# A change to a kernel

A Trainium2 kernel in Tile. Each change is traced through the code before it is run; then its result is given, and at the end why.

## The inputs

From the reference program:

~~~python
D_MODEL = 1024
BATCH = 1
SEQ = 256
DEPTH = 2
N_EVEN = (DEPTH + 1) // 2
N_ODD = DEPTH // 2
EPS = 1e-6
CONF_WIDTH = D_MODEL // 2
CONF_KERNEL = 31
LRU_WIDTH = D_MODEL // 2
LRU_HEADS = 8
LRU_HEAD_DIM = LRU_WIDTH // LRU_HEADS
LRU_CONV = 4
LRU_C = 8.0
AB_IN = 2 * CONF_WIDTH + 2 * LRU_WIDTH
AB_OUT = CONF_WIDTH + LRU_WIDTH
ML_HEADS = 8
ML_V_DIM = D_MODEL
ML_HEAD_V = ML_V_DIM // ML_HEADS
ML_HEAD_QK = ML_HEAD_V // 2
ML_QK_DIM = ML_HEADS * ML_HEAD_QK
ML_CHUNK = 64
ML_IN = 2 * ML_QK_DIM + 2 * ML_V_DIM + 2 * ML_HEADS
D_FF = int(math.ceil(8 * D_MODEL / 3 / 256)) * 256
GRID_W = 64
CTX_LEN = 256
N_Q_HEADS = 8
N_KV_HEADS = 2
GQA_GROUP = N_Q_HEADS // N_KV_HEADS
HEAD_DIM = 64
WINDOW = 128
ATT_BLOCK = 128
ROPE_BASE = 10000.0
Q_DIM = N_Q_HEADS * HEAD_DIM
KV_DIM = N_KV_HEADS * HEAD_DIM
SG_GROUPS = 8
SG_HEAD = 64
SG_WIDTH = SG_GROUPS * SG_HEAD
SG_CHUNK = 128
EVEN_IN = Q_DIM + 2 * KV_DIM + 2 * SG_WIDTH
EVEN_MIX = Q_DIM + SG_WIDTH
CONV_WIDTH = D_MODEL
def setup_inputs(seed=0):
    out = dict(first_inputs(seed))
    for name, value in second_inputs(seed + 1).items():
        if name != "x":
            out[name + "_2"] = value
    return out
def setup_inputs(seed=0):
    import zlib
    import numpy as np
    out = dict(_drawn_inputs(seed))
    spreads = {}
    factors = {'lru_b_a': 8.0,
     'lru_b_x': 8.0,
     'ctx_2': 6.314,
     'c_ctx_2': 2.826,
     'b_ada_2': 2.928,
     'g_norm2_2': 3.016,
     'attn_sink_2': 8.0,
     'g_sgu_2': 6.092,
     'b_spatial_2': 6.629,
     'b_router_group_2': 8.0,
     'b_router_expert_2': 8.0}
    for name, (base, spread) in spreads.items():
        noise = np.random.default_rng([zlib.crc32(name.encode()), seed]).standard_normal(out[name].shape)
        drawn = base * np.exp(spread * noise) if base else spread * noise
        out[name] = __import__('jax').numpy.asarray(drawn.astype(out[name].dtype))
    for name, factor in factors.items():
        out[name] = (out[name] * factor).astype(out[name].dtype)
    return out
~~~

## The kernel

This version passes the check below. Parts that the changes do not touch are left out, as marked.

~~~python
from contextlib import ExitStack, contextmanager
import numpy as np
import concourse.bass as bass
import concourse.tile as tile
from concourse import mybir
from concourse._compat import with_exitstack
from concourse.bass import ds
F32 = mybir.dt.float32
F32R = mybir.dt.float32r
U32 = mybir.dt.uint32
AF = mybir.ActivationFunctionType
ALU = mybir.AluOpType
AX = mybir.AxisListType
PSUM = bass.MemoryType.PSUM
S = 256
D = 1024
# ... lines 17 to 19 left out
SLOT = 64
# ... lines 21 to 24 left out
LAST = 4
# ... lines 26 to 32 left out
NSPL = 4
KMID = 25
KEND = 28
ADAN = 10
ADA1 = 20
ADA3 = 44
PROV = 5
NPD = 7
# ... lines 41 to 48 stand in the diff
    a = w.reshape(8, 128, f // 128, 128).transpose(2, 1, 0, 3)
    return [a[i].reshape(128, 1024) for i in range(f // 128)]
def krows(w):
    return [w[i * 128:(i + 1) * 128] for i in range(w.shape[0] // 128)]
def halves(w):
    r = []
    for h in range(2):
        for i in range(0, w.shape[0], 256):
            a = w[i:i + 256, 512 * h:512 * h + 512]
            r.append(a.reshape(2, 128, 512).transpose(1, 0, 2).reshape(128, 1024))
    return r
PCOLS = {}
# ... lines 61 to 71 left out
for _name, _w in [
    ("ident", 128), ("tri", 128), ("iota", 65),
    ("mlmask", 256), ("ma", 128), ("mb", 128), ("rc", 256), ("rs", 256), ("perm", 128),
# ... lines 75 to 77 left out
NCST = _n
BROW = {"post_mix0": 0, "post_ffn0": 1, "post_mix1": 2, "post_ffn1": 3, "ml_vb": 4, "ml_ob": 5,
        "head_g": 6, "g_final": 7, "g_sgu": 8, "c": 9, "cctx": 10, "rb": 11}
def consts():
    f = np.float32
    c = np.zeros((128, NCST), f)
# ... lines 84 to 99 left out
    put("rs", np.tile(np.sin(ang.astype(np.float64)), (2, 1)))
# ... lines 101 to 109 left out
def host_layout(inp):
# ... lines 111 to 125 left out
    for b, taps in TAPS:
        d = np.zeros((128, 8, 128), f)
        for j, k in enumerate(taps):
            d[i, j, i] = g["conf_conv_w"][0, k, 128 * b:128 * b + 128]
        st.append(d.reshape(128, 1024))
        if b == 3 and taps[0] == 0:
            st.append(np.concatenate([bd(g["lru_w_a"]), bd(g["lru_w_x"])], axis=1))
# ... lines 133 to 152 left out
    st.append(np.zeros((128, 1024), f))
# ... lines 154 to 220 left out
class K:
    def __init__(self, ctx, tc, A, out):
        self.ctx, self.tc, self.A, self.out = ctx, tc, A, out
        nc = self.nc = tc.nc
        self.const = ctx.enter_context(tc.tile_pool(name="const", bufs=1))
        self.sm = ctx.enter_context(tc.tile_pool(name="sm", bufs=4))
# ... lines 227 to 233 left out
        self.n_cst = CST["mlmask"][0]
# ... lines 235 to 241 left out
        self.slots, self.held, self.sps = [], [], []
# ... lines 243 to 251 left out
    def banks(self, **n):
        with ExitStack() as es:
            for name, k in n.items():
                setattr(self, name, es.enter_context(self.tc.tile_pool(name=name, bufs=k, space=PSUM)))
            yield
# ... lines 257 to 262 left out
    def ring(self, es, n, side=None):
        self.n_pool += 1
        pool = es.enter_context(self.tc.tile_pool(name=f"ring{self.n_pool}", bufs=n, **({"side": side} if side else {})))
        self.slots = [pool] * n + self.slots
        es.callback(lambda: setattr(self, "slots", [p for p in self.slots if p is not pool]))
    def hold(self, es, n):
        old, self.slots = self.slots, []
        if n:
            self.ring(es, n, "right")
        self.held, self.slots = self.held + self.slots, old
    def slot(self, slots=None):
        slots = self.slots if slots is None else slots
        pool = slots.pop(0)
        slots.append(pool)
        return pool.tile([128, WT], F32, name="w")
    def cs(self, name):
        o, w = CST[name]
        if o >= self.n_cst:
            o -= self.n_cst
            return self.cst2[:, o:o + w]
# ... lines 283 to 286 left out
    def brow(self, name, n=D):
        t = self.brp.tile([128, D], F32, name="brow")
        i = BROW[name]
        self.nc.scalar.dma_start(t[:, :n], self.A["brow"][i:i + 1, :n].to_broadcast([128, n]))
# ... lines 291 to 293 left out
    def raw_w(self):
        i = self.n_w
        self.n_w += 1
        if i % 2 == 0:
            self.cur_w = self.slot()
            self.last_w = self.nc.sync.dma_start(self.cur_w, self.A["wst"][i // 2])
        return self.cur_w[:, (i % 2) * 1024:(i % 2) * 1024 + 1024]
    def split(self, w):
        n = w.shape[-1]
        sp = self.sps.pop(0)
        self.sps.append(sp)
# ... lines 305 to 308 left out
        with ExitStack() as es:
            if 0 <= self.fine < FINE - EARLY:
                for i in self.gates:
                    es.enter_context(self.tc.issue_after(i.ins))
            self.split_parts(hi, lo, w, n, step)
        return hi, lo
    def split_parts(self, hi, lo, w, n, step):
        for i in range(0, n, step):
            c = slice(i, i + step)
            self.nc.scalar.activation(hi[:, c], w[:, c], AF.Copy)
            self.nc.vector.tensor_sub(lo[:, c], w[:, c], hi[:, c].bitcast(F32))
    def split_to(self, hi, lo, v, eng=None):
        if eng == "v":
            self.nc.vector.tensor_copy(hi, v)
        else:
            self.nc.scalar.activation(hi, v, AF.Copy)
        return self.nc.vector.tensor_sub(lo, v, hi.bitcast(F32))
    def mm(self, *a, **k):
        self.nc.tensor.matmul(*a, **k)
    def bank(self):
        return self.ps.tile([128, 512], F32, name="ps")
    def ws(self, xT, w=None, bank=None):
# ... lines 331 to 333 left out
        o = (bank or self.bank)()[:, :S]
        xh, xl = xT
        for k in range(8):
            self.mm(o, hi[:, k], xh[:, k], start=(k == 0), stop=False)
            self.mm(o, hi[:, k], xl[:, k], start=False, stop=False)
            self.mm(o, lo[:, k], xh[:, k], start=False, stop=(k == 7))
        return o
    def acc4(self):
        return [[self.pa.tile([128, 512], F32, name="pa") for _ in range(2)] for _ in range(2)]
# ... lines 343 to 347 left out
    def ts(self, acc, y, first, last):
        ps = self.passes(y)
        for t in range(2):
            self.ts_t(acc, ps, t, first, last)
    def ts_t(self, acc, ps, t, first, last):
        c = slice(t * 128, t * 128 + 128)
        for i, (lhs, rhs) in enumerate(ps):
            for h in range(2):
                self.mm(acc[t][h], lhs[:, c], rhs[:, h * 512:h * 512 + 512], start=first and i == 0,
                        stop=last and i == len(ps) - 1)
    def acc2(self):
        return [self.pa.tile([128, 512], F32, name="pa") for _ in range(2)]
    def half(self, xT, acc=None):
        acc = acc or self.acc2()
# ... lines 362 to 366 left out
    def half_t(self, acc, xT, w, kp, t):
        c = slice(t * 128, t * 128 + 128)
        for i in range(2):
            k = 2 * kp + i
            rh, rl = (v[:, 512 * i:512 * i + 512] for v in w)
            self.mm(acc, xT[0][:, k, c], rh, start=(k == 0), stop=False)
            self.mm(acc, xT[0][:, k, c], rl, start=False, stop=False)
            self.mm(acc, xT[1][:, k, c], rh, start=False, stop=(k == 7))
    def norm_half(self, acc, *args, **kw):
        ws = []
        def between(*xT):
            for kp in range(4):
                ws.append(self.next_w())
# ... lines 380 to 384 left out
    def ts_last(self, acc, ys, finish, first=False):
        ps = [self.passes(y) for y in ys]
        n = len(ys) - 1
        for t in range(2):
            for i, p in enumerate(ps):
                self.ts_t(acc, p, t, first and i == 0, i == n)
            finish(t)
    def rstd(self, ss, n, w=1):
        nc = self.nc
        ms = self.sm.tile([128, 16], F32, name="ms")
        nc.vector.tensor_scalar(ms[:, :w], ss, 1.0 / n, EPS, op0=ALU.mult, op1=ALU.add)
        rs = self.sm.tile([128, 16], F32, name="rs")
        nc.gpsimd.tensor_tensor(rs[:, :w], ms[:, :w], self.mhalf[:, :w], op=ALU.pow)
        return rs[:, :w]
    def sumsq(self, v):
        j = self.wk.tile([128, 512], mybir.dt.bfloat16, name="junk", bufs=2)
# ... lines 401 to 413 stand in the diff
        nc = self.nc
        ms = self.sm.tile([128, 1], F32, name="ms2")
        nc.vector.tensor_scalar(ms, ss[:, 0:1], ss[:, 1:2], EPS, op0=ALU.add, op1=ALU.add)
        rs = self.sm.tile([128, 1], F32, name="rs2")
        self.last_pow = nc.gpsimd.tensor_tensor(rs, ms, self.mhalf[:, 0:1], op=ALU.pow)
        return rs
    def xhalf(self, x, t):
        return [x[:, t, 0:512], x[:, t, 512:1024]]
    def xn(self):
        return self.xnp.tile([128, 2, D], F32, name="xn")
    def hi_lo(self, pool):
        return [pool.tile([128, 8, S], F32R, name=n) for n in ("xTh", "xTl")]
    def norm_T(self, x, xn, gcol, shcol=None, xT=None, banks=None, rs=None, between=None):
# ... lines 427 to 429 left out
        banks = banks or [self.pa.tile([128, 512], F32, name="pa") for _ in range(4)]
        def evict(k, c):
            o = 256 * (k % 2)
            p = banks[k // 2][:, o + c.start:o + c.stop]
            if shcol is None:
                i = nc.scalar.activation(hi[:, k, c], p, AF.Copy, scale=gcol(k))
                j = nc.vector.scalar_tensor_tensor(lo[:, k, c], p, gcol(k), hi[:, k, c].bitcast(F32),
                                                   op0=ALU.mult, op1=ALU.subtract)
            else:
                v = self.wk.tile([128, S], F32, name="hm")[:, c]
# ... lines 440 to 442 left out
        for t in range(2):
            c = slice(128 * t, 128 * t + 128)
            r = rs[t] if rs else self.rstd2(self.meansq(self.xhalf(x, t)))
            with ExitStack() as es:
                if between and t == 0:
                    es.enter_context(self.ahead())
                nc.vector.tensor_scalar(xn[:, t], x[:, t], r, None, op0=ALU.mult)
                for k in range(8):
                    o = 256 * (k % 2) + 128 * t
                    nc.tensor.transpose(banks[k // 2][:, o:o + 128], xn[:, t, k * 128:k * 128 + 128], self.ident)
# ... lines 453 to 469 left out
    def post(self, acc, g):
        nc = self.nc
        self.xrs, self.early = [None, None], None
        def finish(t):
            ss = self.meansq(acc[t])
            tmp = self.wk.tile([128, 2, 512], F32, name="ptmp", bufs=self.n_tmp)
            for h in range(2):
                nc.vector.tensor_mul(tmp[:, h], acc[t][h], g[:, 512 * h:512 * h + 512])
            rs = self.rstd2(ss)
            self.add_x(t, tmp, rs)
        return finish
    def add_x(self, t, tmp, rs=None):
        nc = self.nc
        ss = self.sm.tile([128, 2], F32, name="xss")
        for h in range(2):
            x = self.x[:, t, 512 * h:512 * h + 512]
            if rs is None:
# ... lines 487 to 493 stand in the diff
        if name in self.taps:
            self.nc.sync.dma_start(self.taps[name], ap)
def phase_ab(self):
    nc, tc = self.nc, self.tc
    with ExitStack() as es:
        es.enter_context(self.banks(ps=4, pa=4))
        p = es.enter_context(tc.tile_pool(name="ab", bufs=1))
        w2 = es.enter_context(tc.tile_pool(name="ab2", bufs=2))
# ... lines 502 to 504 left out
        o, _ = PCOLS["lam"]
# ... lines 506 to 515 left out
        xT = self.norm_T(self.x, self.xn(), lambda k: self.pcol("g_mix", k))
# ... lines 517 to 527 left out
        for c in range(4):
            pr = self.ws(xT)
            nc.scalar.activation(rec[:, c, 4:], pr, AF.Identity, bias=self.pcol("ab_b", 12 + c))
# ... lines 531 to 534 left out
        pz = [self.bank() if n < 31 else None for n in n_dve]
        def conv_pe(taps):
            for c, ks in taps:
                d = self.raw_w().rearrange("p (k c) -> p k c", k=8)
                for j, k in enumerate(ks):
                    self.mm(pz[c][:, :S], d[:, j], y[:, c, 2 + k:2 + k + S], start=(k == n_dve[c]), stop=(k == 30))
# ... lines 541 to 545 left out
        for c in range(4):
# ... lines 547 to 551 left out
            for j, dst, b in ((0, r, "lru_ba"), (1, ii, "lru_bx")):
                ps = self.ps.tile([128, 512], F32, name="ps")
                self.mm(ps[:, :S], lrug[:, j, c], xr[:, c], start=True, stop=True)
# ... lines 555 to 575 left out
        for k in range(1, 31):
            for c in dv:
                if k < n_dve[c]:
                    with ExitStack() as order:
                        if k >= KMID:
                            order.enter_context(tc.issue_after(mid.ins))
                        if k >= KEND:
                            order.enter_context(tc.issue_after(end.ins))
# ... lines 584 to 591 left out
        ps = self.ps.tile([128, 512], F32, name="ps")
        for c in range(4):
            self.mm(ps[:, :S], ob, z[:, c], start=(c == 0), stop=(c == 3))
# ... lines 595 to 598 left out
        pv = self.bank()
        for t in range(2):
            for c in range(4):
                self.mm(pv[:, t:t + 1], sq[:, c, 128 * t:128 * t + 128], ones, start=(c == 0), stop=(c == 3))
# ... lines 603 to 606 left out
        ps = self.bank()
        for t in range(2):
            self.mm(ps[:, 128 * t:128 * t + 128], sd[:, t:t + 1].to_broadcast([128, 128]), self.ident,
                    start=True, stop=True)
        for c in range(4):
            nc.vector.tensor_mul(z[:, c], z[:, c], ps[:, :S])
            nc.scalar.activation(z[:, c], z[:, c], AF.Silu, scale=self.pcol("cln_g", c), bias=self.pcol("cln_b", c))
        self.cond()
        acc = self.acc4()
        yh, yl = xT
        ys = [(h[:, c],) for c in range(4)] + [(z[:, c],) for c in range(4 - NSPL)]
# ... lines 618 to 638 left out
def phase_ffn(self, l, tiles):
    nc, tc = self.nc, self.tc
    with ExitStack() as es:
        es.enter_context(self.banks(pa=4, ps=4))
        p = es.enter_context(tc.tile_pool(name="ffn", bufs=1))
        adap = es.enter_context(tc.tile_pool(name="adap", bufs=1))
        w2 = es.enter_context(tc.tile_pool(name="ffn2", bufs=3))
        gpost = self.brow(f"post_ffn{l}")
        xT = self.norm_T(self.x, self.xn(), lambda k: self.pcol("g_ffn", 8 * l + k), rs=self.xrs)
        acc = self.acc4()
# ... lines 649 to 667 left out
        for c in range(0, NC, 2):
            ys = gate_up(c)
# ... lines 670 to 677 left out
        ys = (before[1] + prev[1])[4 - LAST:]
# ... lines 679 to 684 left out
def phase_ml(self):
    nc, tc = self.nc, self.tc
    with ExitStack() as es:
        first = es.enter_context(ExitStack())
        first.enter_context(self.banks(ps=4, pn=2, pa=2))
        w2 = es.enter_context(tc.tile_pool(name="ml2", bufs=2))
# ... lines 691 to 693 left out
        acc = [self.bank() for _ in range(2)]
# ... lines 695 to 709 left out
        o_, _ = PCOLS["ml_gb"]
# ... lines 711 to 719 left out
        o2, _ = PCOLS["ml_qkb"]
# ... lines 721 to 744 left out
        ps = self.ps.tile([128, 512], F32, name="ps")
# ... lines 746 to 752 left out
        ss = p.tile([128, 2, 8], F32, name="hss")
        f = p.tile([128, 2, 8], F32, name="f")
        mask = self.cs("mlmask")
        def norms(c):
# ... lines 757 to 763 left out
            rs = self.rstd(sm[:, 2].rearrange("p t h -> p (t h)"), 128, 8).rearrange("p (t h) -> p t h", t=2)
# ... lines 765 to 800 left out
        es.enter_context(self.banks(ps=4, pa=4))
        yh, yl = xT
        acc = self.acc4()
# ... lines 804 to 820 left out
        ps = self.ps.tile([128, 512], F32, name="ps")
# ... lines 822 to 832 left out
def ada(self, p, tiles, n=3):
    nc = self.nc
    o = PCOLS["bada"][0]
    with self.background():
        cb = self.cb
        for i in tiles:
# ... lines 839 to 841 left out
            ctx = l == 0 and i < 16
# ... lines 843 to 855 left out
def gain(self, gname, l, sc):
    o, _ = PCOLS[gname]
# ... lines 858 to 862 left out
        ps = self.ps.tile([128, 512], F32, name="ps")
# ... lines 864 to 868 left out
def kv(self, xT, off, rope, w2, parts="kv"):
    nc, kc, vc = self.nc, self.kc, self.vc
    if "k" in parts:
        ps = self.ws(xT)
# ... lines 873 to 880 left out
    if "v" in parts:
        ps = self.ws(xT)
        t = w2.tile([128, S], F32, name="vt")
        nc.scalar.activation(t, ps, AF.Copy)
        pt = self.bank()
# ... lines 886 to 888 left out
def ctx_setup(self, pool):
    nc = self.nc
    self.kvp = pool
    self.cst2 = pool.tile([128, NCST - self.n_cst], F32, name="cst2")
    nc.sync.dma_start(self.cst2, self.A["cst"][:, self.n_cst:])
    self.cb = pool.tile([128, 2, D], F32, name="cb")
    self.kc = pool.tile([128, 2, 2 * S], F32, name="kc")
# ... lines 896 to 903 left out
def ctx_norm(self, cp, cx):
# ... lines 905 to 907 left out
    o, _ = PCOLS["g_n1"]
    nc.vector.scalar_tensor_tensor(G, self.adax[:, 8:16], 1.0, self.pc[:, o:o + 8], op0=ALU.add, op1=ALU.mult)
    return self.norm_T(cx, cx, lambda k: G[:, k:k + 1], lambda k: self.adax[:, k:k + 1], xT=self.hi_lo(cp),
                       banks=[self.bank() for _ in range(4)])
def phase_even(self, tail):
    nc, tc = self.nc, self.tc
    yh, yl = self.xT
    if 1:
        with ExitStack() as es:
            es.enter_context(self.banks(ps=4, tp=1, pv=1, pa=2))
            w2 = es.enter_context(tc.tile_pool(name="ev2", bufs=2))
            p = es.enter_context(tc.tile_pool(name="ev", bufs=1))
            self.even_body(p, w2, yh, yl)
        tail()
        with self.banks(ps=4, pa=4):
            g1 = self.brp.tile([128, D], F32, name="brow")
            self.bcast_cols(self.adacol(0, "g1"), g1)
            self.moe_setup(0, self.mset)
            acc = self.acc4()
            order = (4, 5, 6, 7, 0, 1, 2, 3)
            for j, k in enumerate(order[:8 - LAST]):
# ... lines 929 to 931 left out
def even_body(self, p, w2, yh, yl):
    nc = self.nc
    wsp = self.wk.tile([128, 2, 512], F32, name="ptmp", bufs=self.n_tmp).rearrange("p a (h i) -> p (a h) i", h=4)
    nc.scalar.dma_start(wsp, self.A["wsp"].rearrange("p (h i) -> p h i", h=8))
    gsgu = self.brow("g_sgu", 512)
    nsink = p.tile([128, 8], F32, name="nsink")
    o, _ = PCOLS["sink"]
# ... lines 939 to 941 left out
    acc = [self.bank() for _ in range(2)]
    xT = self.norm_half(acc, self.x, self.xn(), lambda k: G1[:, k:k + 1], lambda k: sh[:, k:k + 1],
                        xT=self.hi_lo(p), rs=self.xrs,
                        banks=[self.pa.tile([128, 512], F32, name="pa"), self.pa.tile([128, 512], F32, name="pa"),
                               self.tp.tile([128, 512], F32, name="tp"), self.pv.tile([128, 512], F32, name="pv")])
    for i in range(ADA3, 48):
        for a in range(2):
            w = p.tile([128, D], F32, name="wa")
            nc.sync.dma_start(w, self.A["wada"][i][:, D * a:D * a + D])
            self.ada_col(w, 1, 2 * i - 48 + a, False, None)
    uz = self.xn().rearrange("p t (a d) -> p (t a) d", a=2)
    ug, z = uz[:, 0:2], uz[:, 2:4]
    for t in range(2):
# ... lines 955 to 958 left out
        rs = self.rstd(self.sumsq(z[:, t]), 512)
        nc.vector.scalar_tensor_tensor(z[:, t], z[:, t], rs, gsgu[:, :512], op0=ALU.mult, op1=ALU.mult)
    self.kv(xT, S, True, w2)
    qr = self.wk.tile([128, 2, 512], F32, name="ptmp", bufs=self.n_tmp).rearrange("p a (c s) -> p (a c) s", c=2)
# ... lines 963 to 969 left out
    acc = self.half(xT)
    for t in range(2):
        nc.scalar.activation(ug[:, t], acc[t], AF.Gelu)
    o, _ = PCOLS["bsp"]
    for hh in range(2):
        ps = self.bank()
        for i in range(4):
            h = 4 * hh + i
            self.mm(ps[:, 128 * i:128 * i + 128], wsp[:, h], z[:, :, 64 * h:64 * h + 64], start=True, stop=True)
        for i in range(4):
            h = 4 * hh + i
# ... lines 981 to 984 left out
def attend(self, q, c, mc, mk, nsink, w2, oh, ol):
# ... lines 986 to 989 left out
    for g in range(2):
        ps = self.bank()
        self.mm(ps, q, self.kc[:, g], start=True, stop=False)
        self.mm(ps[:, mc], self.ident, mk, start=False, stop=True)
# ... lines 994 to 1004 left out
    PT = w2.tile([128, 2, 4, 128], F32, name="PT")
    for g in range(2):
        pt = self.tp.tile([128, 512], F32, name="tp")
        for kb in range(4):
            nc.tensor.transpose(pt[:, 128 * kb:128 * kb + 128], P[:, g, 128 * kb:128 * kb + 128], self.ident)
        if g:
            nc.vector.tensor_copy(PT[:, g], pt.rearrange("p (k q) -> p k q", k=4))
        else:
            nc.scalar.activation(PT[:, g], pt.rearrange("p (k q) -> p k q", k=4), AF.Copy)
    po = self.pv.tile([128, 512], F32, name="pv")
    for kb in range(4):
        for g in range(2):
            r = slice(64 * g, 64 * g + 64)
            self.mm(po[r, 0:128], self.vc[:, kb, r], PT[:, g, kb], start=(kb == 0), stop=(kb == 3),
                    tile_position=(0, 64 * g))
    nc.scalar.activation(oh, po[:, 0:128], AF.Copy)
    nc.vector.tensor_sub(ol, po[:, 0:128], oh.bitcast(F32))
def gated_add(self, acc, g):
    nc = self.nc
    self.xrs, self.early = [None, None], None
    def finish(t):
        tmp = self.wk.tile([128, 2, 512], F32, name="ptmp", bufs=self.n_tmp)
        for h in range(2):
            nc.vector.tensor_mul(tmp[:, h], acc[t][h], g[:, 512 * h:512 * h + 512])
        self.add_x(t, tmp)
    return finish
def rope(self, ps, out, pool):
    nc = self.nc
    t = pool.tile([128, S], F32, name="rt")
    nc.scalar.activation(t, ps, AF.Copy)
    pp = self.ps.tile([128, 512], F32, name="ps")
    self.mm(pp[:, :S], self.cs("perm"), t, start=True, stop=True)
    u = pool.tile([128, S], F32, name="ru")
    nc.vector.tensor_mul(u, pp[:, :S], self.cs("rs"))
    nc.vector.tensor_mul(out, t, self.cs("rc"))
    nc.vector.tensor_add(out, out, u)
def phase_odd(self, tail):
# ... lines 1042 to 1048 stand in the diff
        G1 = self.gain("g_n1", 1, self.adacol(1, "sc1"))
        sh = self.adacol(1, "sh1")
        xT = self.norm_T(self.x, p.tile([128, 2, D], F32, name="yh"), lambda k: G1[:, k:k + 1], lambda k: sh[:, k:k + 1],
                         xT=self.hi_lo(q), rs=self.xrs)
        ring = q.tile([128, 2, S + 2], F32, name="yc")
        nc.vector.memset(ring[:, :, 0:1], 0.0)
# ... lines 1055 to 1057 left out
        for c in range(8):
            cg = self.ws(xT)
            t = cgv[:, c % 2, 0]
            nc.scalar.activation(t, cg, AF.Copy)
# ... lines 1062 to 1074 left out
        g1 = p.tile([128, D], F32, name="g1")
        self.bcast_cols(self.adacol(1, "g1"), g1)
        self.moe_setup(1, self.mset)
        acc = self.acc4()
# ... lines 1079 to 1085 left out
def moe_setup(self, l, p):
    nc = self.nc
    G2 = p.tile([128, 8], F32, name="G2")
    o, _ = PCOLS["g_n2"]
# ... lines 1090 to 1093 left out
    nc.sync.dma_start(wr, self.A["wr"][l].rearrange("p (k e) -> p k e", k=8))
    rb = p.tile([128, 36], F32, name="rb")
    i = BROW["rb"]
    nc.sync.dma_start(rb, self.A["brow"][i:i + 1, 64 * l:64 * l + 36].to_broadcast([128, 36]))
    big = self.kvp.tile([128, 2, D], F32, name="cb")
    wrG = big[:, 0].rearrange("p (k e) -> p k e", k=8)
    nc.gpsimd.memset(wrG, 0.0)
    ps = self.bank()
    for k in range(8):
        nc.vector.tensor_scalar(wrG[:, k, 0:36], wr[:, k], G2[:, k:k + 1], None, op0=ALU.mult)
        self.mm(ps[:, 0:36], sh[:, k:k + 1].to_broadcast([128, 128]), wr[:, k], start=(k == 0), stop=(k == 7))
# ... lines 1105 to 1112 stand in the diff
    L = p.tile([128, 2, 36], F32, name="L")
    for t in range(2):
        raw = p.tile([128, D], F32, name="XT", bufs=2)
        for h in range(2):
            ps = self.bank()
            for k in range(4):
                c = 512 * h + 128 * k
                nc.tensor.transpose(ps[:, 128 * k:128 * k + 128], self.x[:, t, c:c + 128], self.ident)
            if t == 0:
                nc.scalar.activation(raw[:, 512 * h:512 * h + 512], ps, AF.Copy)
            else:
                nc.vector.tensor_copy(raw[:, 512 * h:512 * h + 512], ps)
        pl = self.pa.tile([128, 512], F32, name="pa")
        for k in range(8):
            self.mm(pl[:, 0:128], raw[:, 128 * k:128 * k + 128], wrG[:, k], start=(k == 0), stop=(k == 7))
        nc.vector.scalar_tensor_tensor(L[:, t], pl[:, 0:36], rs[t], rb, op0=ALU.mult, op1=ALU.add)
    x0 = p.tile([128, 2, D], F32, name="x0")
    for t in range(2):
        nc.scalar.activation(x0[:, t], self.x[:, t], AF.Copy)
# ... lines 1132 to 1147 left out
    em = p.tile([128, 2, 32], F32, name="em")
    nc.vector.tensor_add(em.rearrange("p t (g e) -> p t g e", g=4), el.rearrange("p t (g e) -> p t g e", g=4),
# ... lines 1150 to 1152 left out
    for t in range(2):
        nc.vector.max(top[:, t], em[:, t])
        nc.vector.max_index(ti[:, t], top[:, t], em[:, t])
# ... lines 1156 to 1158 left out
    A = p.tile([128, 2, 32], F32, name="As")
    for t in range(2):
        nc.vector.tensor_scalar(A0[:, t], i32, tf[:, t, 0:1], None, op0=ALU.is_equal)
    for t in range(2):
        nc.vector.scalar_tensor_tensor(A[:, t], i32, tf[:, t, 1:2], A0[:, t], op0=ALU.is_equal, op1=ALU.add)
    tri = self.cs("tri")
    pos = p.tile([128, 2, 32], F32, name="pos")
    pp = [self.ps.tile([128, 512], F32, name="ps") for _ in range(2)]
    self.mm(pp[0][:, 0:32], tri, A[:, 0], start=True, stop=True)
    self.mm(pp[1][:, 0:32], one.to_broadcast([128, 128]), A[:, 0], start=True, stop=False)
    self.mm(pp[1][:, 0:32], tri, A[:, 1], start=False, stop=True)
    for t in range(2):
        nc.vector.scalar_tensor_tensor(pos[:, t], pp[t][:, 0:32], 1.0, A[:, t], op0=ALU.add, op1=ALU.mult)
    W = p.tile([128, 2, 32], F32, name="Wt")
    fl = p.tile([1, 1], I32, name="flag")
    with self.background():
# ... lines 1175 to 1179 left out
        nc.scalar.activation(d, d, AF.Exp)
        nc.vector.tensor_scalar(w0, d, 1.0, None, op0=ALU.add)
        nc.vector.tensor_mul(w0, w0, gs)
        nc.vector.reciprocal(w0, w0)
        nc.vector.tensor_mul(w1, w0, d)
        for t in range(2):
# ... lines 1186 to 1225 stand in the diff
            for nm in ("wg", "wu"):
                ps = [self.ps.tile([128, 512], F32, name="ps") for _ in range(2)]
                for q in range(4):
                    w = p.tile([128, 2, 512], F32, name="XT", bufs=2)
                    nc.sync.dma_start(w, self.A[nm][l, ds(e, 1), 256 * q:256 * q + 256].rearrange(
                        "o (k p) f -> p (o k) f", p=128))
                    for t in range(2):
                        for k in range(2):
                            j = 2 * q + k
# ... lines 1235 to 1243 stand in the diff
                for k in range(4):
                    nc.tensor.transpose(pt[:, 128 * k:128 * k + 128], hid[:, 128 * k:128 * k + 128], self.ident)
                nc.scalar.activation(hT[t], pt.rearrange("p (k s) -> p k s", k=4), AF.Copy)
            acc = self.acc4()
            for q in range(4):
                w = p.tile([128, 1024], F32, name="XT", bufs=2)
                nc.sync.dma_start(w, self.A["wd"][l, ds(e, 1), 128 * q:128 * q + 128].rearrange("o p f -> p (o f)"))
                for t in range(2):
                    for h in range(2):
                        self.mm(acc[t][h], hT[t][:, q], w[:, 512 * h:512 * h + 512], start=(q == 0), stop=(q == 3))
# ... lines 1254 to 1260 stand in the diff
    pr, r = divmod(i, 12)
    m, r = divmod(r, 4)
    e, q = 2 * pr + r % 2, r // 2
    w = self.slot(slots)
    if m < 2:
        src = self.A[("wg", "wu")[m]][l, e, 512 * q:512 * q + 512]
    else:
        src = self.A["wd"][l, e, 256 * q:256 * q + 256]
# ... lines 1269 to 1271 left out
def prefetch(self, l, n, slots=None):
    for _ in range(n):
        self.ready.append(self.load_expert(l, self.n_load, slots))
        self.n_load += 1
def expert_pair(self, l):
    while len(self.ready) < 4:
        self.prefetch(l, 1)
    w, self.ready = self.ready[:4], self.ready[4:]
    return [w[0::2], w[1::2]]
# ... lines 1281 to 1304 stand in the diff
                                            op0=ALU.is_equal, op1=ALU.mult)
            with self.background() if pr == 0 else ExitStack():
                for t in range(2):
                    for e in range(2):
                        j = 2 * pr + e
                        nc.vector.tensor_scalar(Pw[:, t, e], iota, pos[:, t, j:j + 1], W[:, t, j:j + 1],
                                                op0=ALU.is_equal, op1=ALU.mult)
            XT = p.tile([128, 8, 2 * SLOT], F32, name="XT", bufs=2)
# ... lines 1313 to 1319 stand in the diff
                        for k in range(4 * q, 4 * q + 4):
                            o = ps[:, 128 * (k % 4):128 * (k % 4) + 128]
                            for t in range(2):
                                self.mm(o, x0[:, t, 128 * k:128 * k + 128], P[:, t],
                                        start=(t == 0), stop=(t == 1))
                            if k % 2:
                                nc.scalar.activation(XT[:, k], o, AF.Identity, scale=G2[:, k:k + 1],
                                                     bias=sh[:, k:k + 1])
                            else:
                                nc.vector.tensor_scalar(XT[:, k], o, G2[:, k:k + 1], sh[:, k:k + 1],
                                                        op0=ALU.mult, op1=ALU.add)
                    for k in range(4 * q, 4 * q + 4):
                        for j in range(2):
# ... lines 1333 to 1345 stand in the diff
            for k in range(4):
                for h in range(2):
                    for j in range(2):
                        o = 1024 * (k % 2) + 512 * h
# ... lines 1350 to 1398 stand in the diff
def kernel_body(ctx: ExitStack, tc: tile.TileContext, A, out: bass.AP):
    k = K(ctx, tc, A, out)
    k.ada_setup()
    k.ring(ctx, R1)
    with ExitStack() as right:
        with ExitStack() as first:
            k.n_tmp = 2
            k.wk = first.enter_context(tc.tile_pool(name="wk", bufs=2))
            k.brp = first.enter_context(tc.tile_pool(name="brp", bufs=2))
            k.xT = k.hi_lo(first.enter_context(tc.tile_pool(name="xT", bufs=1)))
            k.splitting(first, SPA)
            more = first.enter_context(ExitStack())
            k.splitting(more, SPB)
            k.xnp = more.enter_context(tc.tile_pool(name="xn", bufs=1))
            k.ctx_setup(ctx.enter_context(tc.tile_pool(name="kvp", bufs=1, side="right")))
# ... lines 1414 to 1418 left out
            def tail():
                more.close()
                k.mset = right.enter_context(tc.tile_pool(name="mset", bufs=1, side="right"))
# ... lines 1422 to 1424 left out
                k.prefetch(0, R2A, k.held[R2Z:])
            k.phase_even(tail)
            k.prefetch(0, R1)
        k.hold(right, R2B)
        k.prefetch(0, R2B, k.held[-R2B:])
# ... lines 1430 to 1436 stand in the diff
            k.splitting(es, SPO)
            k.phase_odd(lambda: k.hold(right, R2D))
        k.prefetch(1, NPD)
        k.prefetch(1, R2D, k.held[:])
        k.prefetch(1, R1 + R2Z + R2A + R2B - NPD)
        k.slots += k.held
        k.phase_moe(1)
_OUT = ((1, S, D), "float32")
def kernel(**inputs):
# ... lines 1446 to 1448 left out
    arrays, A = {}, {}
    for name, a in host_layout(inputs).items():
        arrays[f"in_{name}_dram"] = a
        A[name] = nc.dram_tensor(f"in_{name}_dram", a.shape, mybir.dt.from_np(a.dtype), kind="ExternalInput").ap()
    out = nc.dram_tensor("out_0_dram", _OUT[0], mybir.dt.from_np(np.dtype(_OUT[1])), kind="ExternalOutput").ap()
    with tile.TileContext(nc) as tc:
        kernel_body(tc, A, out[0])
    r = _run(nc, [arrays], core_ids=[0])
    return r.results[0]["out_0_dram"]
~~~

## The check

Each version is built for the chip and then run in the instruction-level simulator with its race detector on. The run must end, and the outputs must be finite and agree with the reference within bounds. A version can fail by a data race, a semaphore race, a deadlock, NaN or inf, wrong values, a read of memory that it has not written, or a refusal by the build. The simulator fills memory that was never written with NaN and refuses most reads of bytes that still belong to an earlier tile. Tile gives a tile its slot at its first write; tiles of one tag take their slots in the order in which the code first writes them, while other ready work may be reordered; a deadlock over slots is found when the kernel is built. The race detector takes semaphore waits and drains, with what follows from them, as order. Queue order serves between TensorE's matmuls and transposes, except in the row-tile case below; on another engine it does not order a compute instruction's write after an earlier compute instruction's read, whatever the distance. It also counts as data races, when nothing orders them, two engines on one PSUM bank and 32-partition quadrant, reads included; two matmuls from different row tiles of one tiling mode into one bank and quadrant; and two Pool instructions in which different Q7 cores both read or both write the same 16 partitions, the cores being counted from each operand's start partition. A wait on an engine's compute instruction covers its earlier compute instructions. Most reads of SBUF or PSUM bytes last written under another tensor's name are refused, padding included.

## Change 1, to the kernel above

~~~diff
--- before.py
+++ after.py
@@ -41,8 +41,9 @@
 R2Z = 2
 R2A = 7
 R2B = 1
-R2C = 4
+R2C = 6
 R2D = 2
+BK = dict(pa=2, gu=2, ps=4)
 TAPS = [(3, range(i, min(i + 8, 31))) for i in range(0, 31, 8)] + [(2, range(i, i + 8)) for i in range(31 - 8 * NTAP, 31, 8)]
 def chunks(w):
     f = w.shape[1]
@@ -401,13 +402,13 @@
         ss = self.sm.tile([128, 2], F32, name="ss")
         self.nc.scalar.activation(j[:, :v.shape[-1]], v, AF.Square, accum_out=ss[:, 0:1])
         return ss[:, 0:1]
-    def meansq(self, hs, ss=None):
+    def meansq(self, hs, ss=None, junk=None):
         if ss is None:
             ss = self.sm.tile([128, 2], F32, name="ss")
         for h, v in enumerate(hs):
             if v is None:
                 continue
-            j = self.wk.tile([128, 512], mybir.dt.bfloat16, name="junk", bufs=2)
+            j = self.wk.tile([128, 512], mybir.dt.bfloat16, name="junk", bufs=2) if junk is None else junk
             self.nc.scalar.activation(j, v, AF.Square, scale=1.0 / 32, accum_out=ss[:, h:h + 1])
         return ss
     def rstd2(self, ss):
@@ -487,7 +488,7 @@
                 nc.vector.tensor_add(x, x, tmp[:, h])
             else:
                 nc.vector.scalar_tensor_tensor(x, tmp[:, h], rs, x, op0=ALU.mult, op1=ALU.add)
-            self.meansq([x, None] if h == 0 else [None, x], ss)
+            self.meansq([x, None] if h == 0 else [None, x], ss, tmp[:, h])
         self.xrs[t] = self.rstd2(ss)
         self.early = self.early or self.tc.cur_priority
     def tap(self, name, ap):
@@ -1042,7 +1043,7 @@
     nc, tc = self.nc, self.tc
     with ExitStack() as es:
         es.enter_context(self.banks(pa=4, ps=4))
-        p = es.enter_context(tc.tile_pool(name="od", bufs=1))
+        p = self.wk = es.enter_context(tc.tile_pool(name="od", bufs=1))
         inp = es.enter_context(ExitStack())
         q = inp.enter_context(tc.tile_pool(name="odi", bufs=1))
         cgv = self.kvp.tile([128, 2, 2 * S], F32, name="kc").rearrange("p i (j s) -> p i j s", j=2)
@@ -1105,8 +1106,9 @@
     nc.vector.tensor_add(rb, rb, ps[:, 0:36])
     g2 = big[:, 1]
     self.bcast_cols(self.adacol(l, "g2"), g2)
+    self.tmp = big[:, 0].rearrange("p (h d) -> p h d", h=2)
     self.router = G2, sh, wrG, rb, g2
-def route(self, l, p, w2):
+def route(self, l, p):
     nc, tc = self.nc, self.tc
     G2, sh, wrG, rb, _ = self.router
     rs = self.xrs
@@ -1186,40 +1188,38 @@
             nc.vector.scalar_tensor_tensor(W[:, t], i32, tf[:, t, 1:2], w1[:, t:t + 1].to_broadcast([128, 32]),
                                            op0=ALU.is_equal, op1=ALU.mult)
             nc.vector.scalar_tensor_tensor(W[:, t], A0[:, t], w0[:, t:t + 1], W[:, t], op0=ALU.mult, op1=ALU.add)
-        mx = w2.tile([128, 1], F32, name="mx")
+        mx = p.tile([128, 1], F32, name="mx")
         nc.vector.tensor_reduce(mx, pos, axis=AX.XY, op=ALU.max)
         pm = self.ps.tile([128, 512], F32, name="ps")
         nc.tensor.transpose(pm[0:1, 0:128], mx, self.ident)
-        m1 = w2.tile([1, 1], F32, name="m1")
+        m1 = p.tile([1, 1], F32, name="m1")
         nc.vector.tensor_reduce(m1, pm[0:1, 0:128], axis=AX.X, op=ALU.max)
         nc.vector.tensor_scalar(fl, m1, float(SLOT) + 0.5, None, op0=ALU.is_ge)
     return x0, rs, pos, W, fl
-def overflow(self, l, p, w2, x0, rs, pos, W, fl, hids, hTs):
+def overflow(self, l, p, x0, rs, pos, W, fl, y, hh, Ps):
     nc, tc = self.nc, self.tc
     G2, sh, _, _, g2 = self.router
     flag = nc.values_load(fl, min_val=0, max_val=1, skip_runtime_bounds_check_because="a comparison's result")
     with tc.If(flag):
-        wv = p.tile([128, 2, 32], F32, name="wov")
+        wv = p.tile([128, 2, 32], F32, name="em")
         nc.vector.tensor_scalar(wv, pos, float(SLOT) + 0.5, None, op0=ALU.is_ge)
         nc.vector.tensor_mul(wv, wv, W)
-        h2 = []
-        for h in range(2):
-            hk = w2.tile([128, 4, S], F32, name="y")
+        h2 = [y.rearrange("p (k s) -> p k s", k=4), self.tmp.rearrange("p h (k s) -> p (h k) s", k=2)]
+        for h, hk in enumerate(h2):
             for k in range(4):
                 c = 512 * h + 128 * k
-                xn = w2.tile([128, 2, 128], F32, name="PTm")
+                xn = p.tile([128, 2, 128], F32, name="PTm")
                 ps = self.bank()
                 for t in range(2):
                     nc.vector.tensor_scalar(xn[:, t], x0[:, t, c:c + 128], rs[t], None, op0=ALU.mult)
                     nc.tensor.transpose(ps[:, 128 * t:128 * t + 128], xn[:, t], self.ident)
                 j = 4 * h + k
                 nc.scalar.activation(hk[:, k], ps[:, :S], AF.Identity, scale=G2[:, j:j + 1], bias=sh[:, j:j + 1])
-            h2.append(hk)
         wd = tc.dram_tile([2, 128, 32], F32, name=f"wov{l}")
         for t in range(2):
             nc.sync.dma_start(wd[t], wv[:, t])
         with tc.For_i(0, NEXP, 1) as e:
-            wc = w2.tile([128, 2], F32, name="wc")
+            wc = p.tile([128, 2], F32, name="wc")
             for t in range(2):
                 nc.sync.dma_start(wc[:, t:t + 1], wd[t, :, ds(e, 1)])
             gu = []
@@ -1235,9 +1235,9 @@
                             self.mm(ps[t], h2[j // 4][:, j % 4, 128 * t:128 * t + 128], w[:, k],
                                     start=(j == 0), stop=(j == 7))
                 gu.append(ps)
-            hT = [hTs[:, t] for t in range(2)]
+            hT = [hh[:, t].rearrange("p (k s) -> p k s", k=4) for t in range(2)]
+            hid = Ps.rearrange("p i t s -> p (i t s)")
             for t in range(2):
-                hid = hids[:, t]
                 nc.scalar.activation(hid, gu[0][t], AF.Silu)
                 nc.vector.tensor_mul(hid, hid, gu[1][t])
                 pt = self.ps.tile([128, 512], F32, name="ps")
@@ -1254,7 +1254,7 @@
             for t in range(2):
                 for h in range(2):
                     c = slice(512 * h, 512 * h + 512)
-                    tmp = self.wk.tile([128, 2, 512], F32, name="ptmp", bufs=self.n_tmp)[:, 0]
+                    tmp = hid
                     nc.vector.scalar_tensor_tensor(tmp, acc[t][h], wc[:, t:t + 1], g2[:, c], op0=ALU.mult, op1=ALU.mult)
                     nc.vector.tensor_add(self.x[:, t, c], self.x[:, t, c], tmp)
 def load_expert(self, l, i, slots=None):
@@ -1281,24 +1281,23 @@
 def phase_moe(self, l):
     nc, tc = self.nc, self.tc
     with ExitStack() as es:
-        es.enter_context(self.banks(ps=4, pa=4) if l == 0 else self.banks(pa=4, ps=4))
+        es.enter_context(self.banks(**BK))
         p = es.enter_context(tc.tile_pool(name="moe", bufs=1))
-        w2 = es.enter_context(tc.tile_pool(name="moe2", bufs=2))
         n = R2C - l * R2D
         self.ring(es, n)
         self.prefetch(l, n)
         G2, sh, _, _, g2 = self.router
-        x0, rs, pos, W, fl = self.route(l, p, w2)
+        x0, rs, pos, W, fl = self.route(l, p)
         iota = self.cs("iota")[:, 1:65]
         kvp = self.kvp
         Ps = kvp.tile([128, 4, 128], F32, name="vc").rearrange("p (i t) s -> p i t s", i=2)
-        hids = kvp.tile([128, 2, 2 * S], F32, name="kc")
-        hTs = kvp.tile([128, NCST - self.n_cst], F32, name="cst2")[:, 0:1024].rearrange("p (i k s) -> p i k s", i=2, k=4)
-        ys, pts = [], []
+        hh = kvp.tile([128, 2, 2 * S], F32, name="kc")
+        hid, hT = hh[:, 0], hh[:, 1].rearrange("p (k s) -> p k s", k=4)
+        y = kvp.tile([128, NCST - self.n_cst], F32, name="cst2")[:, 0:D]
         n_pair = NEXP // 2
         for pr in range(n_pair):
             P = Ps[:, pr % 2]
-            Pw = w2.tile([128, 2, 2, SLOT], F32, name="Pw")
+            Pw = p.tile([128, 2, 2, SLOT], F32, name="Pw")
             for t in range(2):
                 for e in range(2):
                     nc.vector.tensor_scalar(P[:, t, SLOT * e:SLOT * e + SLOT], iota, pos[:, t, 2 * pr + e:2 * pr + e + 1], rs[t],
@@ -1313,7 +1312,7 @@
             gu = []
             for m in range(2):
                 wt = self.expert_pair(l)
-                gu.append(self.ps.tile([128, 512], F32, name="ps"))
+                gu.append(self.gu.tile([128, 512], F32, name="gu"))
                 for q in range(2):
                     if m == 0:
                         ps = self.ps.tile([128, 512], F32, name="ps")
@@ -1333,13 +1332,11 @@
                             self.mm(gu[m][64 * j:64 * j + 64], XT[:, k, SLOT * j:SLOT * j + SLOT],
                                     wt[j][k // 4][:, 512 * (k % 4):512 * (k % 4) + 512],
                                     start=(k == 0), stop=(k == 7), tile_position=(0, 64 * j))
-            hid = hids[:, pr % 2]
             nc.scalar.activation(hid, gu[0], AF.Silu)
             nc.vector.tensor_mul(hid, hid, gu[1])
             pt = self.ps.tile([128, 512], F32, name="ps")
             for k in range(4):
                 nc.tensor.transpose(pt[:, 128 * k:128 * k + 128], hid[:, 128 * k:128 * k + 128], self.ident)
-            hT = hTs[:, pr % 2]
             nc.scalar.activation(hT, pt.rearrange("p (k s) -> p k s", k=4), AF.Copy)
             wt = self.expert_pair(l)
             py = [self.pa.tile([128, 512], F32, name="pa") for _ in range(2)]
@@ -1350,49 +1347,41 @@
                         self.mm(py[h][64 * j:64 * j + 64], hT[:, k, 64 * j:64 * j + 64],
                                 wt[j][k // 2][:, o:o + 512],
                                 start=(k == 0), stop=(k == 3), tile_position=(0, 64 * j))
-            y = w2.tile([128, D], F32, name="y")
             nc.vector.tensor_copy(y[:, 0:512], py[0])
             nc.scalar.activation(y[:, 512:], py[1], AF.Copy)
-            ys.append(y)
             pt = self.ps.tile([128, 512], F32, name="ps")
             for t in range(2):
                 nc.tensor.transpose(pt[:, 128 * t:128 * t + 128], Pw[:, t].rearrange("p a b -> p (a b)"), self.ident)
-            PT = w2.tile([128, 2, 128], F32, name="PTm")
+            PT = p.tile([128, 2, 128], F32, name="PTm")
             nc.scalar.activation(PT, pt[:, :S].rearrange("p (t s) -> p t s", t=2), AF.Copy)
-            pts.append(PT)
-            if pr % 2 == 1 or pr >= n_pair - 2:
-                self.combine(pts, ys, g2, pr == n_pair - 1)
-                ys, pts = [], []
+            self.combine(PT, y, g2, pr == n_pair - 1)
             if pr == PROV:
-                self.overflow(l, p, w2, x0, rs, pos, W, fl, hids, hTs)
+                self.overflow(l, p, x0, rs, pos, W, fl, y, hh, Ps)
         if l == 1:
-            self.final(p, w2)
+            self.final(p, x0)
     self.tap(f"moe{l}", self.x.rearrange("p t d -> p (t d)"))
-def combine(self, pts, ys, g2, last):
+def combine(self, PT, y, g2, last):
     nc = self.nc
     self.xrs, self.early = [None, None], None
     for t in range(2):
-        tmp = self.wk.tile([128, 2, 512], F32, name="ptmp", bufs=self.n_tmp)
+        tmp = self.tmp
         for h in range(2):
             c = slice(512 * h, 512 * h + 512)
             po = self.pa.tile([128, 512], F32, name="pa")
-            n = len(ys)
-            for i in range(n):
-                self.mm(po, pts[i][:, t], ys[i][:, c], start=(i == 0), stop=(i == n - 1))
+            self.mm(po, PT[:, t], y[:, c], start=True, stop=True)
             nc.vector.tensor_mul(tmp[:, h], po, g2[:, c])
             if not last:
                 nc.vector.tensor_add(self.x[:, t, c], self.x[:, t, c], tmp[:, h])
         if last:
             self.add_x(t, tmp)
-def final(self, p, w2):
+def final(self, p, o):
     nc = self.nc
     g = p.tile([128, D], F32, name="XT", bufs=2)
     i = BROW["g_final"]
     nc.sync.dma_start(g, self.A["brow"][i:i + 1].to_broadcast([128, D]))
     for t in range(2):
-        o = w2.tile([128, D], F32, name="y")
-        nc.vector.scalar_tensor_tensor(o, self.x[:, t], self.xrs[t], g, op0=ALU.mult, op1=ALU.mult)
-        nc.sync.dma_start(self.out[128 * t:128 * t + 128], o)
+        nc.vector.scalar_tensor_tensor(o[:, t], self.x[:, t], self.xrs[t], g, op0=ALU.mult, op1=ALU.mult)
+        nc.sync.dma_start(self.out[128 * t:128 * t + 128], o[:, t])
 for _f in (moe_setup, combine, load_expert, prefetch, expert_pair, route, overflow, phase_moe, final):
     setattr(K, _f.__name__, _f)
 @with_exitstack
@@ -1430,7 +1419,6 @@
         k.slots = k.held[:-R2B] + k.slots + k.held[-R2B:]
         k.held = []
         k.n_tmp = 1
-        k.wk = ctx.enter_context(tc.tile_pool(name="wk2", bufs=1))
         k.phase_moe(0)
         k.n_load = 0
         with ExitStack() as es:
~~~

### Trace

Step 1, the diff in order.
- Constants: R2C goes 4 to 6 and `BK = dict(pa=2, gu=2, ps=4)` is new.
- `meansq` takes an optional `junk`; `add_x` passes `tmp[:, h]`.
- `phase_odd`: `self.wk` becomes pool "od"; `wk2` is removed at the end of the diff.
- `moe_setup`: `self.tmp` is a view of `big[:, 0]`, the bytes of `wrG`.
- `route`: `mx` and `m1` move to `p`.
- `overflow`: `wv` takes tag "em"; `h2` lies in `y` and `self.tmp`; `xn` and `wc` move to `p`; `hT` lies in `hh`, `hid` in `Ps`; the final `tmp` is `hid`.
- `phase_moe`: banks from BK, `moe2` gone, `gu` gets its own PSUM tag, `hid`, `hT` and `y` are single, and `combine` runs on every pair.
- `final`: output staged in `x0`.

Step 2, ring and space. A slot is WT wide; `raw_w` takes two 1024-column halves, so WT is 2048 fp32, 8192 bytes. The ring grows by 2, 16384 bytes. Freed from `moe2`, twice over: y 4096, Pw 1024, PTm 1024, and mx, m1, wc at 32 each, which is 2 x 6240 = 12480. Freed from `wk2`: ptmp 4096 and junk 2 x 1024, so 6144, plus hm 1024 if counted. wov frees 256. Added in `p`: 1024 + 1024 + 96 = 2144. Net freed without hm: 12480 + 6144 + 256 - 2144 = 16736 against 16384. The phase shrinks by at least 352 bytes, so space does not refuse it. For l=1 the ring is 6 - 2 = 4, was 2, the same difference. In `phase_odd`, ptmp, junk and hm move from `wk2` into "od" and the sum stays.

Step 3, `add_x` with junk. The DVE reads `tmp[:, h]` in `tensor_add(x, x, tmp[:, h])`, then ScalarE writes Square of x to `tmp[:, h]`. Both are [128, 512] and the output is fp32 in SBUF, which is legal. The write follows the read across engines, and both go through one tile, so the generated dependencies order them. Nothing reads tmp afterwards before `tensor_mul` for t=1 rewrites it.

Step 4, is `self.wk` used after its pool closes? In `phase_moe(0)` it names the closed "wk". Visible users are `sumsq`, `meansq` without junk, `norm_T`, `post`, `gated_add`. The last `combine` reaches `add_x`, which now supplies junk; `overflow` uses `hid`. No printed line in the moe phase touches it. Lines 1132 to 1147 of `route` are left out.

Step 5, `self.tmp` over `wrG`. Readers of `wrG` are the `pl` matmuls in `route`. The first `combine` writes `tmp[:, h]` later in the same tile, so that write waits. `g2 = big[:, 1]` is disjoint. `moe_setup(1)` makes a new "cb" and a new `self.tmp`, which closes the stale-view question.

Step 6, single buffers in the pair loop. Pair 0: `hid` is written by Silu, multiplied, transposed; `hT`, then `y` [128, 1024] is written in both halves from `py`, read by `combine`. Pair 1 rewrites all of it, each time in full. Pair 15 does the same with `last` true. `y` is `[:, 0:D]` of the cst2 tile, the same 1024 columns that `hTs` took. Loss of overlap only.

Step 7, PSUM in the pair loop. 2 + 2 + 4 = 8 banks. Each pair has two `gu` tiles, both freed after the Silu and the multiply. `py` takes both pa slots; the two copies into `y` free them; `po` then takes one at a time. Nothing in `combine` holds two unfinished tiles against a third. The router's `pl` takes one pa at a time too. The pair loop proceeds.

Step 8, SBUF views in `overflow`. `h2[0]` is y as [128, 4, 256]; `h2[1]` merges h (step 512) and k (step 256), giving [128, 4, 256], a regular pattern. j = 0..7 is written in full before `h2[j // 4][:, j % 4, ...]` is read. `Ps` merges back to 512 columns for `hid`; pair 6 rebuilds its P afterwards. `em` is read last in `max_index` in `route`, so `wv` can take the slot. PTm with one slot: each `xn` is released after its transposes, before the next is written.

Step 9, the gate and up banks in `overflow`. wg takes 2 ps tiles and wu 2, all four. `pt` for t=0 needs one: gu[0][0] has its last reader in the Silu, which comes before `pt`'s first write. It gets a slot.

Step 10, the down projection in `overflow`. Its lines are unchanged:
`acc = self.acc4()`, which is four `self.pa.tile(...)` of tag "pa", now from a pool with `pa=2`. Can four accumulators live in two slots?
The loop is q outer, t, then h inner: `self.mm(acc[t][h], hT[t][:, q], w[...], start=(q == 0), stop=(q == 3))`.
- q=0, t=0: acc[0][0] takes slot 0, acc[0][1] takes slot 1.
- q=0, t=1: acc[1][0] needs a slot. Slot 0 is released only after acc[0][0]'s last accessor, the `scalar_tensor_tensor(tmp, acc[t][h], ...)` that follows its q=3 matmul.

Step 11, could reordering rescue it by finishing acc[0] first? That needs w for q = 1, 2, 3. These are `p.tile([128, 1024], F32, name="XT", bufs=2)`. w0 and w1 fill the two slots. w2 needs w0 released, and w0's readers include the q=0 matmuls into acc[1][0] and acc[1][1], which are stuck. So acc[0][0] can reach q=1 but not q=2. The cycle is acc[1][0] to acc[0][0]'s release, to q=2, to w2, to w0's release, to acc[1][0]. No order breaks it.

Step 12, is this code built at all? `if pr == PROV` with PROV = 5 is a Python test, true once per layer, and the `tc.If(flag)` body is scheduled whatever the flag's value at run time. The cycle is therefore in the build of layer 0.

Step 13, `final`. `o[:, t]` overwrites x0, whose last readers are pair 15's gathers. Same tile, shape [128, D], ordered.

Step 14, weighing. The space sum and the reused SBUF views close. The accumulator cycle of steps 10 and 11 is certain on every schedule and arises while slots are allocated, before anything runs. Forecast: the build finds a deadlock over the "pa" slots in `overflow`.

Verdict before the run: it deadlocks (chance of passing: 3 in 100).

### Result

The version deadlocked.

~~~text
DeadlockException: Deadlock detected!
Tile XT_9056 (needed by I-9057, InstDMACopy from kernel.py::1250) is waiting for a slot of tag 'XT' (without tag= or offset=, a tile's tag is its name) of pool 'moe' (bufs=2); all of that tag's slots are held by XT_9044, XT_9050.
Tile pa_9042 (needed by I-9048, InstMatmult from kernel.py::328) is waiting for a slot of tag 'pa' (without tag= or offset=, a tile's tag is its name) of pool 'pa' (bufs=2); all of that tag's slots are held by pa_9040, pa_9041.
If the tiles on a line above must be live at the same time, raise bufs= for their tag or give some of them another tag.
  line 1442, in kernel: with tile.TileContext(nc) as tc:
~~~

## Trying a fix

Steps 10 and 11 found it: `pa_9042`, third tile of `acc4()`, waits on `pa_9040` and `pa_9041`, while `XT_9056` waits on `XT_9044` and `XT_9050`. Four accumulators need four banks; the two `gu` banks of `BK` are idle in `overflow`, so they can carry the second token half.

~~~diff
--- before.py
+++ after.py
@@ -1245,5 +1245,5 @@
                     nc.tensor.transpose(pt[:, 128 * k:128 * k + 128], hid[:, 128 * k:128 * k + 128], self.ident)
                 nc.scalar.activation(hT[t], pt.rearrange("p (k s) -> p k s", k=4), AF.Copy)
-            acc = self.acc4()
+            acc = [self.acc2(), [self.gu.tile([128, 512], F32, name="gu") for _ in range(2)]]
             for q in range(4):
                 w = p.tile([128, 1024], F32, name="XT", bufs=2)
~~~

Two `pa` and two `gu` slots hold all four sums, so every q=0 matmul can run and free its `XT` slot. Pair 5's `gu` tiles end at the multiply, and pair 6's come later in tag order. PSUM stays at 8 banks and no SBUF is added. The remaining risk is what the deadlock hid: the reused views in `overflow`. Chance of passing: 84 in 100.

The patched version passed the check.

The pass confirms that the accumulator cycle is gone and that the space total and left-out uses of `self.wk` do not stop the build. It does not show whether `tc.If(flag)` was taken, and the patched version was not run on a chip. The patch cures the fault, keeps the whole change and adds no weight loads. Every other printed `acc4()` call runs under `pa=4`.

## Why change 1 failed

Tiles that must be live at the same time have to fit the slots of their tag. The rule comes from the code's `bufs` values, the stated slot rule and the message. Before the change both layers' `banks` calls gave `pa=4`, one slot for each tile of `acc4()`, so none of the four had to wait for another to be released, and each weight slot could be released after its matmuls.

On a chip. The build stops while the instructions are being ordered, so no program exists and nothing reaches a chip.

The trace in hindsight. The forecast was right. Step 10 decided it by counting four "pa" tiles against two slots, and step 11 closed the escape by reordering. Step 4's list of the visible users of `self.wk` is incomplete: `even_body` takes two `ptmp` tiles from it, but does so before `phase_moe(0)`, while that pool is open, so the step's conclusion stands. Step 2's sum for the moe phase, 16736 bytes freed against 16384 added, is right. Its last sentence is wrong on the printed lines, which make no `junk` tile in "od": `norm_T` is given `rs=self.xrs`, and `add_x` now passes `tmp[:, h]`. Unless a left-out line makes one, `phase_odd` needs 2048 bytes less than before and does not keep the same sum, so the conclusion on space is not weakened.

Step 2 takes WT as 2048 from `raw_w`, since its definition is not printed. Step 4's doubt about `self.wk` and step 8's "read last in `max_index`" rest partly on left-out lines. The failing build settled none of the view or values steps. The patched version keeps those parts of the change, and its pass bears them out under the check; for the values inside `overflow` it does so only if the run took that branch, which the result does not show.

To carry over. When a pool's `bufs` is cut, find every user of that tag, including helpers like `acc4` and code under `tc.If`, and count the tiles live at once. Where accumulators stay open across a loop that streams weights, check whether a waiting accumulator also holds the weight slots.
